# A change to a kernel

A Trainium2 kernel in raw Bass. Each change is traced through the code before it is run; then its result is given, and at the end why.

## The inputs

From the reference program:

~~~python
D_MODEL = 1024
BATCH = 1
SEQ = 256
DEPTH = 1
HEAD_DIM = 64
A_HEADS = 4
B_HEADS = 4
C_HEADS = 8
C_KV_HEADS = 2
A_W = A_HEADS * HEAD_DIM
B_W = B_HEADS * HEAD_DIM
C_QW = C_HEADS * HEAD_DIM
C_KVW = C_KV_HEADS * HEAD_DIM
N_BRANCH = 3
IN_SIZES = (A_W, A_W, A_W, B_W, B_W, B_W, B_HEADS, C_QW, C_KVW, C_KVW, D_MODEL, D_MODEL, D_MODEL)
IN_COLS = sum(IN_SIZES)
MOBA_BLOCK = 256
MOBA_TOPK = 3
Q_BLOCK = 128
WINDOW = 128
NUM_BUCKETS = 32
MAX_DISTANCE = 4096
D_FF = 2816
CONV_WIDTH = 3
EPS = 1e-6
NEG = -1e30
SCALE = HEAD_DIM ** -0.5
MEM_LEN = 256
D_MIX = D_MODEL
D_RWKV = D_MIX // 2
D_CONV = D_MIX - D_RWKV
RWKV_HEAD = 64
RWKV_HEADS = D_RWKV // RWKV_HEAD
CONV_WIDTH_2 = 31
DECAY_LORA = 64
AAA_LORA = 64
MV_LORA = 32
GATE_LORA = 128
XA_HEADS = 4
XA_HEAD_DIM = D_MODEL // XA_HEADS
D_FF_2 = -(-8 * D_MODEL // (3 * 256)) * 256
RMS_EPS = 1e-6
LN_EPS = 1e-5
GN_EPS = 64e-5
DECAY_SCALE = math.exp(-0.5)
N_RWKV_COLS = 3 * D_RWKV + DECAY_LORA + AAA_LORA + GATE_LORA
def setup_inputs(seed=0):
    out = dict(first_inputs(seed))
    for name, value in second_inputs(seed + 1).items():
        if name != "x":
            out[name + "_2"] = value
    return out
def setup_inputs(seed=0):
    import zlib
    import numpy as np
    out = dict(_drawn_inputs(seed))
    spreads = {}
    factors = {'sinks': 3.041, 'conv_b': 2.691, 'conv_ln_b_2': 4.463, 'k_k_2': 7.708, 'lnx_b_2': 5.841}
    for name, (base, spread) in spreads.items():
        noise = np.random.default_rng([zlib.crc32(name.encode()), seed]).standard_normal(out[name].shape)
        drawn = base * np.exp(spread * noise) if base else spread * noise
        out[name] = __import__('jax').numpy.asarray(drawn.astype(out[name].dtype))
    for name, factor in factors.items():
        out[name] = (out[name] * factor).astype(out[name].dtype)
    return out
~~~

## The kernel

This version passes the check below. Parts that the changes do not touch are left out, as marked.

~~~python
import math
from contextlib import ExitStack
import numpy as np
import concourse.bass as bass
from concourse import mybir
F32 = mybir.dt.float32
F32R = mybir.dt.float32r
ALU = mybir.AluOpType
ACT = mybir.ActivationFunctionType
AX = mybir.AxisListType
P = 128
T = 256
TT = T // P
D = 1024
KD = D // P
HD = 64
D_FF = 2816
FT = D_FF // P
PAIRS = FT // 2
# ... lines 20 to 24 left out
CHUNK = 64
CHUNKS = T // CHUNK
TAPS = 31
# ... lines 28 to 33 left out
MEM_A, MEM_B, MEM_C = 2, 5, 1
# ... lines 35 to 38 left out
FIRST_SLAB, _n = {}, 0
for _name, _count in STAGE_SLABS:
    FIRST_SLAB[_name] = _n
# ... lines 42 to 46 left out
FIRST_UNIT, _n = {}, 0
for _name, _count in STAGE_UNITS:
    FIRST_UNIT[_name] = _n
    _n += _count
UNIT_SIGNAL, _others = {}, 0
for _name, _count in STAGE_UNITS:
    for _i in range(_count):
# ... lines 54 to 59 left out
        if _slab is None:
            _others += 1
# ... lines 62 to 68 stand in the diff
for _name, _count in VEC_PARTS:
    VEC[_name] = _n
    _n += _count
# ... lines 72 to 77 stand in the diff
LEVELS = 6
# ... lines 79 to 93 stand in the diff
    MASKS[_name] = (_n, _count)
# ... lines 95 to 104 left out
MEM_DONE, _n = {}, 0
# ... lines 106 to 108 left out
def gate_place(i):
    stage = "gates_" + "abc"[i // 4]
    return FIRST_SLAB[stage] + i % 4, FIRST_UNIT[stage] + i % 4
def mem_place(i):
    stage, j = ("mem_a", i) if i < MEM_A else ("mem_b", i - MEM_A) if i < MEM_A + MEM_B else ("mem_c", i - MEM_A - MEM_B)
    return FIRST_SLAB[stage] + j, FIRST_UNIT[stage] + j + (stage == "mem_b" and j >= 2)
# ... lines 115 to 121 stand in the diff
    "dve_step",
# ... lines 123 to 134 left out
    "gc_ready", "gsq_ready", "gvar_ready", "grs_ready", "ginv_ready", "gb_ready", "gain_ready", "y_final",
# ... lines 136 to 143 stand in the diff
    def do(self, instruction):
        instruction.then_inc(self.semaphore, 1)
        self.count += 1
    def settle(self):
        if self.turn is None:
            self.engine.wait_ge(self.semaphore, self.count)
        else:
            self.engine.wait_ge(self.semaphore, self.turn * self.per_turn + self.count)
def build(nc, x_in, mem_in, weights, fb_w, pairs_vec, vec_in, rows_in, masks_in, late_in, onehot_in, table_in,
          row_small, lora_in, bias_scratch, out):
    with ExitStack() as ctx:
        def sb(name, shape, dt=F32, where=ctx):
            return where.enter_context(nc.sbuf_tensor(name, shape, dt))
        sems = {name: ctx.enter_context(nc.semaphore(name)) for name in SEMAPHORES}
        raw_in = [ctx.enter_context(nc.semaphore(f"raw_in_{s}")) for s in range(RAW)]
        out_freed = [sems["out_freed_0"], sems["out_freed_1"]]
        ps = ctx.enter_context(nc.psum_tensor("ps", [P, 8, 512], F32))
# ... lines 161 to 164 left out
        xn = sb("xn", [P, TT, D])
        shared = ExitStack()
        hT_hi = sb("hT_hi", [P, KD, T], F32R, shared)
        hT_lo = sb("hT_lo", [P, KD, T], F32R, shared)
        shared.close()
        tok = sb("tok", [P, 3, TT, 512])
# ... lines 171 to 176 stand in the diff
        stat = sb("stat", [P, 64])
# ... lines 178 to 202 left out
        hTm_hi = sb("hTm_hi", [P, KD, T], F32R)
        hTm_lo = sb("hTm_lo", [P, KD, T], F32R)
        feed = ExitStack()
# ... lines 206 to 212 stand in the diff
        glu = sb("glu", [P, 4, TAPS - 1 + T], F32, rwkv)
# ... lines 214 to 258 left out
        def bank(b):
            return ps[:, b, :]
        def banks(b, count):
            return ps[:, b:b + count, :].rearrange("p a n -> p (a n)")
        ident, ones_head, ones_all = m("ident"), m("ones_head"), m("ones_all")
        block = ctx.enter_context(nc.Block())
# ... lines 265 to 276 stand in the diff
                for s in range(RAW):
                    sp.wait_ge(sems["lo_ready"], turn * RAW + (s + 1))
                    src = weights[bass.ds(turn * RAW + (RAW + s), 1)].rearrange("a p n -> (a p) n")
                    sp.dma_start(raw[:, s, :], src).then_inc(raw_in[s], 16)
            for n in range((turns + 1) * RAW, SLABS):
# ... lines 282 to 301 stand in the diff
            pool.wait_ge(sems["bias_rows_out"], 32)
            for first, width in ((0, 2 * P), (2 * P, P)):
                src = bass.AP(bias_scratch.tensor, 0, [[1, P], [BIAS_ROW, 12], [1, width]])
                pool.dma_start(bias[:, :, first:first + width], src).then_inc(sems["bias_in"], 16)
            pool.wait_ge(sems["cum_row_ready"], 1)
            pool.dma_start(bias_scratch[12:16, 0:T], forget[:, 3, :]).then_inc(sems["cum_row_out"], 16)
# ... lines 308 to 321 stand in the diff
                                        taps.unsqueeze(2).broadcast_to([P, TAPS, 32]), ALU.mult)\
                    .then_inc(sems["taps_ready"], 1)
            pool.wait_ge(sems["x_ready"], X_READY["ln_f"] + TT)
# ... lines 325 to 337 stand in the diff
                    act.wait_ge(sems["slab_used"], n - SPLIT + 1 + SLABS_PER_TURN * turn)
                A(w_hi[:, n % SPLIT, :], raw[:, n % RAW, :], ACT.Copy).then_inc(sems["hi_ready"], 1)
            def splits(last):
# ... lines 341 to 353 stand in the diff
                    A(stat[:, 4 * q + TT + t:4 * q + TT + t + 1], stat[:, 4 * q + t:4 * q + t + 1], ACT.Sqrt,
# ... lines 355 to 367 stand in the diff
                return bank(u % 2)
            def evacuated(u, instruction):
# ... lines 370 to 380 stand in the diff
            act.wait_ge(sems["bias_ps_ready"], 1)
            A(bias_row[0:4, 0, :], ps[0:4, 6, 0:BIAS_ROW], ACT.Copy).then_inc(sems["bias_row_ready"], 1)
            A(bias_row[0:8, 1, :], ps[0:8, 7, 0:BIAS_ROW], ACT.Copy).then_inc(sems["bias_row_ready"], 1)
            n0, u0 = FIRST_SLAB["qkv"], FIRST_UNIT["qkv"]
# ... lines 385 to 412 left out
            def outputs(g):
                for o in (2 * g, 2 * g + 1):
                    act.wait_ge(sems["pv_ready"], o + 1)
                    A(oT_hi[:, o, :], ps[:, 6 + o % 2, 0:T], ACT.Copy).then_inc(sems["oT_hi_ready"], 1)
# ... lines 417 to 419 left out
            splits(n0 + 4)
# ... lines 421 to 426 stand in the diff
                for i in range(3 * g + 3, 3 * g + 6):
# ... lines 428 to 449 left out
                A(hT_hi[:, k, :], mg[:, k, :], ACT.Copy).then_inc(sems["hT_hi_ready"], 1)
# ... lines 451 to 453 left out
            sumsq("ln2", lambda t: x[:, t, :], x_tile("w_o"))
# ... lines 455 to 459 left out
            def up_pair(p, turn=0):
# ... lines 461 to 464 left out
                        act.wait_ge(sems["g_lo_ready"], p - 1 + 2 * turn)
# ... lines 466 to 474 left out
                A(ub[:, p % 2, 0, :, :], ub[:, p % 2, 0, :, :], ACT.Silu).then_inc(sems["silu_ready"], 1)
# ... lines 476 to 483 left out
            n_d, n_a = FIRST_SLAB["down"], FIRST_SLAB["mem_a"]
            splits(n_d + 3)
# ... lines 486 to 493 stand in the diff
                    dst, src = kmT[:, 2 * i:2 * i + 2, :].rearrange("p a n -> p (a n)"), unit(u)
# ... lines 495 to 507 stand in the diff
                for c, (dst, mu) in enumerate(tiles):
                    A(dst, src[:, c * T:(c + 1) * T], ACT.Copy, scale=omu[:, mu:mu + 1])\
                        .then_inc(sems["shift_base"], 1)
            def conv_out():
                act.wait_ge(sems["conv_mm"], 1)
                for i in range(4):
                    A(partial[:, i, :], bank(4 + i), ACT.Copy).then_inc(sems["conv_evac"], 1)
# ... lines 515 to 549 left out
                    A(rwide("P"), rwide("P"), ACT.Exp, scale=-DECAY_SCALE).then_inc(sems["decay_ready"], 1)
# ... lines 551 to 603 left out
                A(hT_hi[:, t, :], cacc[:, t, :], ACT.Copy).then_inc(sems["hT_hi_ready"], 1)
# ... lines 605 to 610 left out
            def acc_tile(name):
                return lambda t: (act.wait_ge(sems["acc_ready"], ACCS[name] + 1) if t == 0 else
                                  act.wait_ge(sems["slab_used"], ACC_END[name]))
            memory_until("gc")
            for t in range(4):
                act.wait_ge(sems["y_final"], t // 2 + 1)
                A(hT_hi[:, 4 + t, :], rt("kk", t), ACT.Copy).then_inc(sems["hT_hi_ready"], 1)
            splits(FIRST_SLAB["out2"] + 3)
# ... lines 619 to 627 stand in the diff
                splits(n0 + i + 1)
                evacuated(u0 + i, A(q2T[:, 2 * i:2 * i + 2, :].rearrange("p a n -> p (a n)"), unit(u0 + i), ACT.Copy,
                                    scale=(D // 4) ** -0.5))
            def cross_exps(h):
                act.wait_ge(sems["xnegmax"], h + 1)
                for qt in range(TT):
                    col = 2 * h + qt
                    A(xs[:, h, qt, :], ps[:, 2 + h % 2, qt * T:(qt + 1) * T], ACT.Exp, bias=cst[:, 8 + col:9 + col],
                      accum_out=cst[:, 16 + col:17 + col]).then_inc(sems["xprobs"], 1)
# ... lines 637 to 640 left out
                        .then_inc(sems["hT_hi_ready"], 1)
# ... lines 642 to 654 left out
            sumsq("y3", lambda t: banks(4 + 2 * t, 2), acc_tile("wo2"))
            sumsq("g4", lambda t: x[:, t, :], x_tile("y3"))
# ... lines 657 to 662 left out
                    act.wait_ge(sems["g_lo_ready"], PAIRS + p - 1 + 2 * turn)
# ... lines 664 to 679 left out
            sumsq("y5", lambda t: banks(4 + 2 * t, 2), acc_tile("down2"))
        @block.vector
        def _(dve):
            V = nc.vector
            step = Steps(dve, sems["dve_step"])
# ... lines 685 to 689 left out
            def splits(last):
                while next_slab[0] <= min(last, SLABS - 1):
                    split(next_slab[0])
                    next_slab[0] += 1
            def do(instruction):
                step.do(instruction)
            def settle():
                step.settle()
# ... lines 698 to 705 left out
            def inverse_rms(name, t):
                q = STATS[name]
                rms = stat[:, 4 * q + TT + t:4 * q + TT + t + 1]
                dve.wait_ge(sems["rms_ready"], TT * q + t + 1)
# ... lines 710 to 738 stand in the diff
                .then_inc(sems["fb_split"], 1)
            n0 = FIRST_SLAB["qkv"]
# ... lines 741 to 794 left out
            dve.wait_ge(sems["bias_in"], 32)
# ... lines 796 to 801 left out
            V.tensor_tensor_scan(out=forget[:, 3, :], data0=m("ones_all")[0:4, 0:1].broadcast_to([4, T]), data1=forget[:, 2, :],
                                 initial=0.0, op0=ALU.mult, op1=ALU.add).then_inc(sems["cum_row_ready"], 1)
# ... lines 804 to 875 left out
                        dve.wait_ge(sems["acc_ready"], ACCS[name] + 1)
                    else:
                        dve.wait_ge(sems["slab_used"], ACC_END[name])
                    V.tensor_tensor(x[:, t, :], x[:, t, :], banks(4 + 2 * t, 2), ALU.add).then_inc(sems["x_ready"], 1)
# ... lines 880 to 887 left out
                    .then_inc(sems["g_lo_ready"], 1)
# ... lines 889 to 923 left out
            next_slab[0] = FIRST_SLAB["down"] + 2
# ... lines 925 to 944 stand in the diff
# ... lines 945 to 990 left out
                        do(V.tensor_tensor_scan(out=rt("P", t), data0=m("scan"), data1=rt("w", t), initial=0.0,
                                                op0=ALU.mult, op1=ALU.add))
# ... lines 993 to 1012 left out
                    do(V.tensor_copy(pc[:, :, :], r4("P")[:, :, CHUNK - 1:T:CHUNK]))
# ... lines 1014 to 1155 left out
            for half in range(2):
                span = slice(half * 512, half * 512 + 512)
                dve.wait_ge(sems["gb_ready"], half + 1)
# ... lines 1159 to 1164 left out
            for t in range(4):
# ... lines 1166 to 1178 stand in the diff
            splits(FIRST_SLAB["wq"])
            fill_normed("g2")
            splits(FIRST_SLAB["wo2"])
# ... lines 1182 to 1188 left out
            def cross_low(h):
                dve.wait_ge(sems["hT_hi_ready"], KD * FILL["xa"] + 2 * h + 2)
# ... lines 1191 to 1193 left out
            for h in range(4):
# ... lines 1195 to 1202 left out
                if h >= 1:
                    cross_low(h - 1)
            cross_low(3)
            splits(FIRST_SLAB["gu2"])
            add_normed("y3", "wo2", 2)
            normed("g4")
            fill_normed("g4")
            def gu_pair(p, turn=0):
                n, u = FIRST_SLAB["gu2"] + 2 * p, FIRST_UNIT["gu2"] + 2 * p
# ... lines 1212 to 1222 left out
                gu_pair(2, turn)
# ... lines 1224 to 1230 stand in the diff
            def slab(n, turn=0):
                pe.wait_ge(sems["lo_ready"], n + 1 + SLABS_PER_TURN * turn)
                return w_hi[:, n % SPLIT, :], w_lo[:, n % SPLIT, :]
            def used(instruction):
                instruction.then_inc(sems["slab_used"], 1)
            def bank_free(u, turn=0):
                if u >= 2:
                    pe.wait_ge(out_freed[u % 2], u // 2 + 2 * turn)
            def operand(fill, k):
                pe.wait_ge(sems["hT_lo_ready"], KD * fill + k + 1)
            def three(dst, left, right, first, last):
                mm(dst, left[0], right[0], start=first, stop=False)
                mm(dst, left[0], right[1], start=False, stop=False)
                return mm(dst, left[1], right[0], start=False, stop=last)
            def features(n, u, fill, turn=0, tiles=2, between=None):
                bank_free(u, turn)
                hi, lo = slab(n, turn)
                for c in range(tiles):
                    if c and between:
                        between()
                    for k in range(KD):
                        if fill is not None and c == 0:
                            operand(fill, k)
                        w = slice(k * T + c * P, k * T + (c + 1) * P)
                        last = three(ps[:, u % 2, c * T:(c + 1) * T], (hi[:, w], lo[:, w]),
                                     (hT_hi[:, k, :], hT_lo[:, k, :]), k == 0, k == KD - 1)
# ... lines 1257 to 1273 stand in the diff
                    hi, lo = slab(n0 + i)
                    ready(i)
                    for t in range(TT):
# ... lines 1277 to 1285 left out
                        elif i == count - 1:
                            last.then_inc(sems["acc_ready"], 1)
            def token_narrow(n, u, first, width, between=None):
                hi, lo = slab(n)
                at = 0 if width == T else T
                for t in range(TT):
                    if t and between:
                        between()
                    for k in range(KD):
                        w = slice(k * T + first, k * T + first + width)
                        last = three(ps[:, u % 2, at + t * width:at + (t + 1) * width],
                                     [part[:, k, t * P:(t + 1) * P] for part in (hT_hi, hT_lo)],
# ... lines 1298 to 1304 stand in the diff
                .then_inc(sems["bias_ps_ready"], 1)
            n0, u0 = FIRST_SLAB["qkv"], FIRST_UNIT["qkv"]
            def qkv_slab(i, between=None):
                if i in (2, 5):
                    bank_free(u0 + i)
                    used(token_narrow(n0 + i, u0 + i, 0, T, between))
# ... lines 1311 to 1318 stand in the diff
                for k in range(KD):
                    w = slice(4 * k, 4 * k + 4)
                    last = three(ps[0:4, 6, 0:T], (fbw_hi[:, w], fbw_lo[:, w]), (hT_hi[:, k, :], hT_lo[:, k, :]),
# ... lines 1322 to 1327 stand in the diff
                    last = mm(ps[:, 2, 4 * t:4 * t + 4], forget[:, 3, t * P:(t + 1) * P], ident[0:4, 0:4], start=True,
# ... lines 1329 to 1335 left out
                    qtile, ktile = {"A": (pair, 2 + pair), "B": (4 + pair, 6 + pair), "C": (8 + 2 * (g - 2) + pair, 12)}[kind]
# ... lines 1337 to 1418 left out
            pe.wait_ge(sems["oT_lo_ready"], 8)
# ... lines 1420 to 1440 stand in the diff
                bank_free(u)
                hi, lo = slab(n)
                for c in range(2):
                    for k in range(KD):
                        part = slice(c * P, (c + 1) * P)
                        if i < 4:
                            w = slice(k * T + c * P, k * T + (c + 1) * P)
                            left, right = (hi[:, w], lo[:, w]), (hTm_hi[:, k, :], hTm_lo[:, k, :])
                        else:
                            w = slice(k * T, (k + 1) * T)
                            left, right = (hTm_hi[:, k, part], hTm_lo[:, k, part]), (hi[:, w], lo[:, w])
                        last = three(ps[:, u % 2, c * T:(c + 1) * T], left, right, k == 0, k == KD - 1)
                        if c == 1 and k == KD - 1:
                            used(last)
# ... lines 1455 to 1464 stand in the diff
                for i, (rows, j) in enumerate(((slice(0, 64), 0), (slice(64, 128), 0), (slice(0, 128), 1))):
# ... lines 1466 to 1505 left out
                last.then_inc(sems["conv_sum"], 1)
# ... lines 1507 to 1513 stand in the diff
                    pe.wait_ge(sems["kksq_ready"], 1)
# ... lines 1515 to 1669 left out
            def out_ready(i):
                if i == 1:
                    pe.wait_ge(sems["ginv_ready"], 1)
# ... lines 1673 to 1685 stand in the diff
# ... lines 1686 to 1713 left out
            for h in range(4):
# ... lines 1715 to 1717 left out
# ... lines 1718 to 1725 stand in the diff
    same = j // CHUNK == i // CHUNK
    parts = {"ident": j == i, "ones_head": same, "ones_all": np.ones((P, P))}
# ... lines 1728 to 1742 left out
    masks, late = (np.concatenate([parts[name] for name, _ in names], axis=1).astype(np.float32)
                   for names in (MASK_PARTS, LATE_PARTS))
# ... lines 1745 to 1753 left out
def kernel(**inputs):
# ... lines 1755 to 1765 left out
    up, gu = columns(v["w_up"][0]), columns(v["w_gu_2"][0])
# ... lines 1767 to 1778 left out
# ... lines 1779 to 1788 stand in the diff
# ... lines 1789 to 1791 left out
    masks, late, onehot = shape_constants()
# ... lines 1793 to 1804 left out
~~~

## The check

Each version is built for the chip and then run in the instruction-level simulator with its race detector on. The run must end, and the outputs must be finite and agree with the reference within bounds. A version can fail by a data race, a semaphore race, a deadlock, NaN or inf, wrong values, a read of memory that it has not written, or a refusal by the build. The simulator fills memory that was never written with NaN and refuses most reads of bytes that still belong to an earlier tile.

## Change 1, to the kernel above

~~~diff
--- before.py
+++ after.py
@@ -62,7 +62,7 @@
             UNIT_SIGNAL[FIRST_UNIT[_name] + _i] = ("out_ready", _others)
         else:
             UNIT_SIGNAL[FIRST_UNIT[_name] + _i] = ("slab_used", FIRST_SLAB[_name] + _slab + 1)
-VEC_PARTS = (("ln1", 8), ("ln2", 8), ("g0", 8), ("g2", 8), ("g4", 8), ("mem_g", 8), ("mu", 14),
+VEC_PARTS = (("mem_g", 8), ("mu", 14),
              ("tap", TAPS * 4), ("conv_b", 4), ("ln_g", 4), ("ln_b", 4), ("w0", 4), ("a0", 4),
              ("k_k", 4), ("k_a", 4), ("r_k", 4), ("lnx_g", 4), ("lnx_b", 4), ("b_f", 1))
 VEC, _n = {}, 0
@@ -72,6 +72,7 @@
 VECS = _n
 FILL = {"ln1": 0, "merged": 1, "ln2": 2, "mem": 3, "g0": 4, "mixed": 5, "g2": 6, "xa": 7, "g4": 8}
 TRANSPOSED = ("ln1", "ln2", "mem", "g0", "g2", "g4")
+NORM_GAINS = ("ln1", "ln2", "g0", "g2", "g4")
 STATS = {"ln1": 0, "ln2": 1, "mem": 2, "ln_f": 3, "g0": 4, "y1": 5, "g2": 6, "y3": 7, "g4": 8, "y5": 9}
 ACCS = {"w_o": 0, "down": 1, "out2": 2, "wo2": 3, "down2": 4}
 X_READY = {"w_o": 0, "down": 2, "ln_f": 4, "y1": 6, "y3": 8, "y5": 10}
@@ -79,15 +80,15 @@
 PE_TILES = 2
 TAP_GROUPS = 4
 TAPS_PER_GROUP = 8
-MASK_PARTS = (("ident", P), ("ones_head", P), ("ones_all", P), ("strict_st", CHUNK),
-              ("incl_st", CHUNK), ("ident_st", CHUNK), ("scan", T), ("eps", 1), ("ln_eps", 1), ("gn_eps", 1),
+MASK_PARTS = (("ident", P), ("eps", 1), ("ln_eps", 1), ("gn_eps", 1), ("ones_head", P), ("ones_all", P),
+              ("strict_st", CHUNK), ("incl_st", CHUNK), ("ident_st", CHUNK), ("scan", T),
               ("level0_t", CHUNK), *((f"level{i}", CHUNK) for i in range(LEVELS)),
               ("causal", 384))
 MASKS, _n = {}, 0
 for _name, _count in MASK_PARTS:
     MASKS[_name] = (_n, _count)
     _n += _count
-MASK_COLS = _n
+MASK_COLS, MASKS_FIRST = _n, P + 3
 LATE_PARTS = (("ident32", 32), ("heads", 32), ("center", P), ("spread", 4 * P))
 LATE_AT = _n = MASKS["causal"][0]
 for _name, _count in LATE_PARTS:
@@ -115,7 +116,7 @@
 ACC_END = {name: FIRST_SLAB[name] + dict(STAGE_SLABS)[name] for name in ACCS}
 HEAD_GROUPS = (("A", 0), ("B", 4), ("C", 8), ("C", 12))
 SEMAPHORES = (
-    "consts_in", "masks_ready", "x_in", "small_in", "bias_rows_out", "bias_in", "row_gain_in", "mem_in", "y_out",
+    "consts_in", "masks_ready", "x_in_0", "x_in_1", "small_in", "bias_rows_out", "bias_in", "row_gain_in", "norm_gain_in", "more_masks", "stat_set", "mem_in", "y_out",
     "hi_ready", "lo_ready", "slab_used",
     "out_ready", "out_freed_0", "out_freed_1", "acc_ready",
     "sumsq_ready", "rms_ready", "xn_ready", "xt_ready", "hT_hi_ready", "hT_lo_ready", "x_ready",
@@ -136,8 +137,8 @@
     "xs_ready", "xnegmax", "xprobs", "xnorm", "xpT_ready",
     "xpT_evac", "xpv_ready",
 )
-def transposed_bank(name, k):
-    return k // 2 if name == "mem" else 2 + k // 2 % 2
+def transposed_half(t, half):
+    return 2 + 2 * t + half
 class Steps:
     def __init__(self, engine, semaphore):
         self.engine, self.semaphore, self.count, self.turn, self.per_turn = engine, semaphore, 0, None, 0
@@ -171,6 +172,7 @@
         state = sb("state", [P, 2, 4, HD])
         spare = sb("spare", [P, 512])
         row_gain = sb("row_gain", [P, D])
+        pvec = sb("pvec", [P, PAIRS, 16])
         masks = sb("masks", [P, MASK_WIDTH])
         vec = sb("vec", [P, VECS])
         omu = sb("omu", [P, 14])
@@ -206,7 +208,7 @@
         gT_hi = sb("gT_hi", [P, FT, T], F32R, feed)
         gT_lo = sb("gT_lo", [P, FT, T], F32R, feed)
         ub = sb("ub", [P, 2, 2, 2, T], F32, feed)
-        pvec = sb("pvec", [P, PAIRS, 16], F32, feed)
+        norm_gain = sb("norm_gain", [P, D], F32, feed)
         feed.close()
         rwkv = ExitStack()
         rw = sb("rw", [P, 12, 4 * T], F32, rwkv)
@@ -265,12 +267,8 @@
         @block.sync
         def _(sp):
             for t in range(TT):
-                sp.dma_start(x[:, t, :], x_in[0, t * P:(t + 1) * P, :]).then_inc(sems["x_in"], 16)
+                sp.dma_start(x[:, t, :], x_in[0, t * P:(t + 1) * P, :]).then_inc(sems[f"x_in_{t}"], 16)
             for n in range(RAW):
-                if n == 0:
-                    sp.wait_ge(sems["x_in"], 16 * TT)
-                if n == 1:
-                    sp.wait_ge(sems["masks_ready"], 16)
                 sp.dma_start(raw[:, n, :], weights[n]).then_inc(raw_in[n], 16)
             turns = SLABS // RAW - 1
             with sp.Fori(0, turns) as turn:
@@ -282,20 +280,27 @@
                 sp.wait_ge(sems["lo_ready"], n - RAW + 1)
                 sp.dma_start(raw[:, n % RAW, :], weights[n]).then_inc(raw_in[n % RAW], 16)
             for t in range(TT):
-                sp.wait_ge(sems["x_ready"], X_READY["y5"] + t + 1)
-                sp.dma_start(out[0, t * P:(t + 1) * P, :], x[:, t, :]).then_inc(sems["y_out"], 16)
-            sp.wait_ge(sems["y_out"], 16 * TT)
+                for half in range(2):
+                    cols = slice(half * 512, half * 512 + 512)
+                    sp.wait_ge(sems["x_ready"], X_READY["y5"] + 2 * t + half + 1)
+                    sp.dma_start(out[0, t * P:(t + 1) * P, cols], x[:, t, cols]).then_inc(sems["y_out"], 16)
+            sp.wait_ge(sems["y_out"], 32 * TT)
         @block.gpsimd
         def _(pool):
-            pool.dma_start(vec[:, :], vec_in).then_inc(sems["consts_in"], 16)
+            def load_norm_gain(name):
+                n = 4 + NORM_GAINS.index(name)
+                pool.dma_start(norm_gain[:, :], rows_in[n].partition_broadcast(P)).then_inc(sems["norm_gain_in"], 16)
+            load_norm_gain("ln1")
             for src, dst in ((fb_w, fbw[:, :]), (onehot_in, onehot[:, :, :]), (table_in, table[:, :]),
                              (row_small.partition_broadcast(P), small[:, :])):
                 pool.dma_start(dst, src).then_inc(sems["small_in"], 16)
+            pool.dma_start(vec[:, :], vec_in).then_inc(sems["consts_in"], 16)
+            pool.dma_start(masks[:, MASKS_FIRST:MASK_COLS], masks_in[:, MASKS_FIRST:MASK_COLS])\
+                .then_inc(sems["more_masks"], 16)
             def load_row_gain(n, free_after):
                 if free_after:
                     pool.wait_ge(sems["x_ready"], free_after)
                 pool.dma_start(row_gain[:, :], rows_in[n].partition_broadcast(P)).then_inc(sems["row_gain_in"], 16)
-            load_row_gain(0, 0)
             pool.wait_ge(sems["bias_row_ready"], 2)
             pool.dma_start(bias_scratch[0:4, :], bias_row[0:4, 0, :]).then_inc(sems["bias_rows_out"], 16)
             pool.dma_start(bias_scratch[4:12, :], bias_row[0:8, 1, :]).then_inc(sems["bias_rows_out"], 16)
@@ -308,14 +313,17 @@
             pool.wait_ge(sems["cum_row_out"], 16)
             src = bass.AP(bias_scratch.tensor, 12 * BIAS_ROW, [[0, P], [BIAS_ROW, 4], [1, T]])
             pool.dma_start(sc[:, 1, :, P:384], src).then_inc(sems["cum_in"], 16)
-            pool.wait_ge(sems["x_ready"], X_READY["w_o"] + TT)
+            load_row_gain(0, 0)
             pool.dma_start(pvec[:, :, :], pairs_vec).then_inc(sems["pvec_in"], 16)
+            pool.wait_ge(sems["slab_used"], FIRST_SLAB["w_o"])
+            load_norm_gain("ln2")
             pool.wait_ge(sems["xt_ready"], 4 * (TRANSPOSED.index("ln2") + 1))
+            load_norm_gain("g0")
             for t in range(TT):
                 pool.dma_start(xn[:, t, :], mem_in[0, t * P:(t + 1) * P, :]).then_inc(sems["mem_in"], 16)
             pool.dma_start(masks[:, LATE_AT:LATE_AT + LATE_COLS], late_in).then_inc(sems["late_in"], 16)
             pool.wait_ge(sems["late_in"], 16)
-            pool.wait_ge(sems["x_ready"], X_READY["down"] + TT)
+            pool.wait_ge(sems["g_lo_ready"], PAIRS)
             for t in range(PE_TILES):
                 taps = vec[:, VEC["tap"] + t:VEC["tap"] + 4 * TAPS:4]
                 nc.gpsimd.tensor_tensor(tap_diag[t], m("ident32").unsqueeze(1).broadcast_to([P, TAPS, 32]),
@@ -325,13 +333,17 @@
             pool.dma_start(lora_w[:, :, :], lora_in).then_inc(sems["lora_in"], 16)
             pool.wait_ge(sems["lora_out"], 3)
             load_row_gain(1, 0)
+            pool.wait_ge(sems["hT_lo_ready"], KD * FILL["mixed"] + 4)
+            load_norm_gain("g2")
             load_row_gain(2, X_READY["y1"] + TT)
+            pool.wait_ge(sems["xn_ready"], TT * (TRANSPOSED.index("g2") + 1))
+            load_norm_gain("g4")
             load_row_gain(3, X_READY["y3"] + TT)
         @block.scalar
         def _(act):
             A = nc.scalar.activation
             next_slab = [0]
-            act.dma_start(masks[:, 0:MASK_COLS], masks_in).then_inc(sems["masks_ready"], 16)
+            act.dma_start(masks[:, 0:MASKS_FIRST], masks_in[:, 0:MASKS_FIRST]).then_inc(sems["masks_ready"], 16)
             def split(n, turn=0):
                 act.wait_ge(raw_in[n % RAW], 16 * (n // RAW + 1) + 16 * turn)
                 if n >= SPLIT:
@@ -341,13 +353,16 @@
                 while next_slab[0] <= min(last, SLABS - 1):
                     split(next_slab[0])
                     next_slab[0] += 1
-            def sumsq(name, src, waits=None):
+            def sumsq(name, src, waits=None, between=None):
                 q = STATS[name]
                 for t in range(TT):
+                    if t and between:
+                        between()
                     if waits:
                         waits(t)
-                    A(ub[:, 1, :, :, :].rearrange("p a b n -> p (a b n)") if name == "mem" else xn[:, t, :], src(t), ACT.Square,
-                      accum_out=stat[:, 4 * q + t:4 * q + t + 1]).then_inc(sems["sumsq_ready"], 1)
+                    unused = (ub[:, 1, :, :, :].rearrange("p a b n -> p (a b n)") if name == "mem" else
+                              banks(2, 2) if name[0] == "y" else xn[:, t, :])
+                    A(unused, src(t), ACT.Square, accum_out=stat[:, 4 * q + t:4 * q + t + 1]).then_inc(sems["sumsq_ready"], 1)
                     if name == "ln1":
                         act.wait_ge(sems["masks_ready"], 16)
                     act.wait_ge(sems["sumsq_ready"], TT * q + t + 1)
@@ -355,13 +370,20 @@
                       scale=1.0 / D, bias=m("eps")).then_inc(sems["rms_ready"], 1)
             def x_tile(name):
                 return lambda t: act.wait_ge(sems["x_ready"], X_READY[name] + t + 1)
-            def fill_normed(name):
-                z, col = TRANSPOSED.index(name), VEC["mem_g" if name == "mem" else name]
-                dst = hTm_hi if name == "mem" else hT_hi
+            def fill_memory():
+                z, col = TRANSPOSED.index("mem"), VEC["mem_g"]
                 for k in range(KD):
                     act.wait_ge(sems["xt_ready"], 4 * z + k // 2 + 1)
-                    A(dst[:, k, :], ps[:, transposed_bank(name, k), k % 2 * T:k % 2 * T + T], ACT.Copy,
+                    A(hTm_hi[:, k, :], ps[:, k // 2, k % 2 * T:k % 2 * T + T], ACT.Copy,
                       scale=vec[:, col + k:col + k + 1]).then_inc(sems["hT_hi_ready"], 1)
+            def fill_normed(name, tiles=range(TT)):
+                z = TRANSPOSED.index(name)
+                for t in tiles:
+                    for half in range(2):
+                        act.wait_ge(sems["xt_ready"], 4 * z + 2 * t + half + 1)
+                        A(hT_hi[:, 4 * half:4 * half + 4, t * P:(t + 1) * P],
+                          bank(transposed_half(t, half)).rearrange("p (k n) -> p k n", k=4), ACT.Copy)\
+                            .then_inc(sems["hT_hi_ready"], 2)
             def unit(u, turn=0):
                 signal, count = UNIT_SIGNAL[u]
                 act.wait_ge(sems[signal], count + 4 * turn)
@@ -370,11 +392,12 @@
                 instruction.then_inc(out_freed[u % 2], 1)
             def wait_unit(u):
                 act.wait_ge(out_freed[u % 2], u // 2 + 1)
-            act.wait_ge(sems["x_in"], 16 * TT)
-            sumsq("ln1", lambda t: x[:, t, :])
+            act.wait_ge(sems["stat_set"], 1)
+            A(stat[:, 61:62], stat[:, 60:61], ACT.Sqrt)
+            sumsq("ln1", lambda t: x[:, t, :], lambda t: act.wait_ge(sems[f"x_in_{t}"], 16))
+            fill_normed("ln1", (0,))
             splits(0)
-            act.wait_ge(sems["consts_in"], 16)
-            fill_normed("ln1")
+            fill_normed("ln1", (1,))
             splits(1)
             act.wait_ge(sems["small_in"], 64)
             A(fbw_hi[:, :], fbw[:, :], ACT.Copy).then_inc(sems["fb_hi"], 1)
@@ -421,6 +444,7 @@
             act.wait_ge(sems["z_ready"], 1)
             A(forget[:, 1, :], forget[:, 1, :], ACT.Exp).then_inc(sems["e_ready"], 1)
             act.wait_ge(sems["e_ready"], 1)
+            act.wait_ge(sems["more_masks"], 16)
             A(forget[:, 1, :], forget[:, 1, :], ACT.Ln, bias=m("ones_all")[0:4, 0:1]).then_inc(sems["log1p_ready"], 1)
             for g in range(2):
                 exps(g, (0, 1))
@@ -486,8 +510,8 @@
             act.wait_ge(sems["mem_in"], 32)
             sumsq("mem", lambda t: xn[:, t, :])
             splits(n_d + 6)
-            fill_normed("mem")
-            splits(n_a + MEM_A - 1)
+            fill_memory()
+            splits(n_a)
             def memory_out(i):
                 u = mem_place(i)[1]
                 if i < 4:
@@ -495,13 +519,13 @@
                 else:
                     dst, src = vm[:, :, (i - 4) * T:(i - 3) * T], unit(u).rearrange("p (t n) -> p t n", t=TT)
                 evacuated(u, A(dst, src, ACT.Copy))
-            sumsq("ln_f", lambda t: x[:, t, :], x_tile("down"))
+            sumsq("ln_f", lambda t: x[:, t, :], x_tile("down"), lambda: splits(n_a + 1))
             sumsq("g0", lambda t: x[:, t, :], x_tile("ln_f"))
-            memory_out(0)
-            splits(FIRST_SLAB["in2"])
+            for i in range(MEM_A - 1):
+                memory_out(i)
+                splits(n_a + i + 2)
             fill_normed("g0")
-            for i in range(1, MEM_A):
-                memory_out(i)
+            memory_out(MEM_A - 1)
             splits(FIRST_SLAB["in2"] + 1)
             def mix_base(u, tiles):
                 src = unit(u)
@@ -619,9 +643,8 @@
             splits(FIRST_SLAB["mem_c"])
             sumsq("y1", lambda t: banks(4 + 2 * t, 2), acc_tile("out2"))
             sumsq("g2", lambda t: x[:, t, :], x_tile("y1"))
-            for i in range(8 - MEM_C, 8):
-                memory_out(i)
             splits(FIRST_SLAB["wq"])
+            memory_out(7)
             fill_normed("g2")
             n0, u0 = FIRST_SLAB["wq"], FIRST_UNIT["wq"]
             for i in range(4):
@@ -710,29 +733,43 @@
                 do(V.reciprocal(rms, rms))
                 settle()
                 return rms
-            def normed(name, src=None):
+            def normed(name):
                 for t in range(TT):
-                    V.tensor_scalar(xn[:, t, :], (x if src is None else src)[:, t, :], inverse_rms(name, t), None,
-                                    ALU.mult).then_inc(sems["xn_ready"], 1)
-            def fill_normed(name):
-                z, col = FILL[name], VEC["mem_g" if name == "mem" else name]
-                low, high = (hTm_lo, hTm_hi) if name == "mem" else (hT_lo, hT_hi)
+                    inverse = inverse_rms(name, t)
+                    dve.wait_ge(sems["norm_gain_in"], 16 * (NORM_GAINS.index(name) + 1))
+                    V.scalar_tensor_tensor(out=xn[:, t, :], in0=x[:, t, :], scalar=inverse, in1=norm_gain[:, :],
+                                           op0=ALU.mult, op1=ALU.mult).then_inc(sems["xn_ready"], 1)
+            def fill_normed(name, tiles=range(TT)):
+                for t in tiles:
+                    for half in range(2):
+                        dve.wait_ge(sems["hT_hi_ready"], KD * FILL[name] + 4 * t + 2 * half + 2)
+                        ks, cols = slice(4 * half, 4 * half + 4), slice(t * P, (t + 1) * P)
+                        V.tensor_tensor(hT_lo[:, ks, cols], bank(transposed_half(t, half)).rearrange("p (k n) -> p k n", k=4),
+                                        hT_hi[:, ks, cols].bitcast(F32), ALU.subtract).then_inc(sems["hT_lo_ready"], 2)
+            def normed_memory():
+                for t in range(TT):
+                    V.tensor_scalar(xn[:, t, :], xn[:, t, :], inverse_rms("mem", t), None, ALU.mult)\
+                        .then_inc(sems["xn_ready"], 1)
+            def fill_memory():
+                z, col = FILL["mem"], VEC["mem_g"]
                 for k in range(KD):
                     if k % 2 == 0:
                         dve.wait_ge(sems["hT_hi_ready"], KD * z + k + 2)
-                    V.scalar_tensor_tensor(out=low[:, k, :], in0=ps[:, transposed_bank(name, k), k % 2 * T:k % 2 * T + T],
-                                           scalar=vec[:, col + k:col + k + 1], in1=high[:, k, :].bitcast(F32),
+                    V.scalar_tensor_tensor(out=hTm_lo[:, k, :], in0=ps[:, k // 2, k % 2 * T:k % 2 * T + T],
+                                           scalar=vec[:, col + k:col + k + 1], in1=hTm_hi[:, k, :].bitcast(F32),
                                            op0=ALU.mult, op1=ALU.subtract).then_inc(sems["hT_lo_ready"], 1)
             def fill_low(fill, k, src):
                 dve.wait_ge(sems["hT_hi_ready"], KD * fill + k + 1)
                 V.tensor_tensor(hT_lo[:, k, :], src, hT_hi[:, k, :].bitcast(F32), ALU.subtract)\
                     .then_inc(sems["hT_lo_ready"], 1)
+            V.memset(stat[:, 60:61], 1.0).then_inc(sems["stat_set"], 1)
             normed("ln1")
+            fill_normed("ln1", (0,))
             splits(0)
+            fill_normed("ln1", (1,))
+            splits(1)
             dve.wait_ge(sems["consts_in"], 16)
-            dve.wait_ge(sems["masks_ready"], 16)
-            fill_normed("ln1")
-            splits(1)
+            dve.wait_ge(sems["more_masks"], 16)
             do(V.tensor_scalar(omu[:, :], vec[:, VEC["mu"]:VEC["mu"] + 14], -1.0, 1.0, ALU.mult, ALU.add))
             dve.wait_ge(sems["fb_hi"], 1)
             V.tensor_tensor(fbw_lo[:, :], fbw[:, :], fbw_hi[:, :].bitcast(F32), ALU.subtract)\
@@ -925,20 +962,21 @@
             g_low(0, PAIRS - 1)
             n_d, n_a = FIRST_SLAB["down"], FIRST_SLAB["mem_a"]
             splits(n_d + 4)
-            normed("mem", xn)
+            normed_memory()
             splits(n_d + 6)
-            fill_normed("mem")
+            fill_memory()
             splits(n_a)
             add_acc("down")
-            splits(n_a + MEM_A - 1)
             dve.wait_ge(sems["row_gain_in"], 16)
             for t in range(TT):
+                if t:
+                    splits(n_a + 1)
                 V.scalar_tensor_tensor(out=x[:, t, :], in0=x[:, t, :], scalar=inverse_rms("ln_f", t),
                                        in1=row_gain[:, :], op0=ALU.mult, op1=ALU.mult).then_inc(sems["x_ready"], 1)
-            do(V.memset(glu[:, :, 0:TAPS - 1], 0.0))
             normed("g0")
             splits(FIRST_SLAB["in2"])
             fill_normed("g0")
+            do(V.memset(glu[:, :, 0:TAPS - 1], 0.0))
             n0, u0 = FIRST_SLAB["in2"], FIRST_UNIT["in2"]
             splits(n0 + 1)
             next_tap = [0]
@@ -1166,13 +1204,21 @@
                 dve.wait_ge(sems["y_final"], t // 2 + 1)
                 fill_low(FILL["mixed"], 4 + t, rt("kk", t))
             splits(n_o + 2)
-            def add_normed(name, acc, gain):
+            def add_normed(name, acc, gain, between=None, parts=1):
                 dve.wait_ge(sems["row_gain_in"], 16 * (gain + 1))
                 for t in range(TT):
-                    do(V.scalar_tensor_tensor(out=xn[:, t, :], in0=banks(4 + 2 * t, 2), scalar=inverse_rms(name, t),
-                                              in1=row_gain[:, :], op0=ALU.mult, op1=ALU.mult))
-                    settle()
-                    V.tensor_tensor(x[:, t, :], x[:, t, :], xn[:, t, :], ALU.add).then_inc(sems["x_ready"], 1)
+                    if t == 0:
+                        dve.wait_ge(sems["acc_ready"], ACCS[acc] + 1)
+                    else:
+                        dve.wait_ge(sems["slab_used"], ACC_END[acc])
+                    do(V.tensor_tensor(xn[:, t, :], banks(4 + 2 * t, 2), row_gain[:, :], ALU.mult))
+                    if t and between:
+                        between()
+                    inverse = inverse_rms(name, t)
+                    for part in range(parts):
+                        cols = slice(part * D // parts, (part + 1) * D // parts)
+                        V.scalar_tensor_tensor(out=x[:, t, cols], in0=xn[:, t, cols], scalar=inverse, in1=x[:, t, cols],
+                                               op0=ALU.mult, op1=ALU.add).then_inc(sems["x_ready"], 1)
             splits(FIRST_SLAB["mem_c"])
             add_normed("y1", "out2", 1)
             normed("g2")
@@ -1224,7 +1270,7 @@
             next_slab[0] = FIRST_SLAB["down2"] + 1
             g_low(1, PAIRS - 1)
             splits(SLABS - 1)
-            add_normed("y5", "down2", 3)
+            add_normed("y5", "down2", 3, parts=2)
         @block.tensor
         def _(pe):
             mm = nc.tensor.matmul
@@ -1257,17 +1303,40 @@
                 return last
             def unit_done(instruction):
                 instruction.then_inc(sems["out_ready"], 1)
-            def transposes(name, tiles=range(KD)):
+            def transposes(name, t):
                 z = TRANSPOSED.index(name)
-                pe.wait_ge(sems["xn_ready"], TT * (z + 1))
-                for k in tiles:
-                    if k >= 4 and k % 2 == 0 and name != "mem":
-                        operand(FILL[name], k - 3)
+                pe.wait_ge(sems["xn_ready"], TT * z + t + 1)
+                for half in range(2):
+                    for k in range(4):
+                        last = nc.tensor.transpose(ps[:, transposed_half(t, half), k * P:(k + 1) * P],
+                                                   xn[:, t, (4 * half + k) * P:(4 * half + k + 1) * P], ident)
+                    last.then_inc(sems["xt_ready"], 1)
+            def transpose_memory():
+                pe.wait_ge(sems["xn_ready"], TT * (TRANSPOSED.index("mem") + 1))
+                for k in range(KD):
                     for t in range(TT):
-                        last = nc.tensor.transpose(ps[:, transposed_bank(name, k), k % 2 * T + t * P:k % 2 * T + (t + 1) * P],
+                        last = nc.tensor.transpose(ps[:, k // 2, k % 2 * T + t * P:k % 2 * T + (t + 1) * P],
                                                    xn[:, t, k * P:(k + 1) * P], ident)
                     if k % 2:
                         last.then_inc(sems["xt_ready"], 1)
+            def features_by_token(n, u, name, between):
+                bank_free(u)
+                hi, lo = slab(n)
+                for t in range(TT):
+                    if t:
+                        between()
+                    cols = slice(t * P, (t + 1) * P)
+                    for c in range(2):
+                        for k in range(KD):
+                            if c == 0 and k % 4 == 0:
+                                operand(FILL[name], 4 * t + k // 2 + 1)
+                            w = slice(k * T + c * P, k * T + (c + 1) * P)
+                            last = three(ps[:, u % 2, c * T + t * P:c * T + (t + 1) * P], (hi[:, w], lo[:, w]),
+                                         (hT_hi[:, k, cols], hT_lo[:, k, cols]), k == 0, k == KD - 1)
+                return last
+            def first_slab(stage, name):
+                transposes(name, 0)
+                used(features_by_token(FIRST_SLAB[stage], FIRST_UNIT[stage], name, lambda: transposes(name, 1)))
             def token_products(name, left, ready):
                 n0, count = FIRST_SLAB[name], dict(STAGE_SLABS)[name]
                 for i in range(count):
@@ -1298,7 +1367,8 @@
                                      (hi[:, w], lo[:, w]), k == 0, k == KD - 1)
                 return last
             pe.wait_ge(sems["masks_ready"], 16)
-            transposes("ln1")
+            transposes("ln1", 0)
+            transposes("ln1", 1)
             pe.wait_ge(sems["small_in"], 64)
             mm(ps[0:4, 6, 0:BIAS_ROW], table[:, 0:4], onehot[:, 0, :], start=True, stop=True)
             mm(ps[0:8, 7, 0:BIAS_ROW], table[:, 4:12], onehot[:, 1, :], start=True, stop=True)\
@@ -1311,8 +1381,10 @@
                 elif i == 6:
                     features(n0 + i, u0 + i, None, tiles=1)
                     used(token_narrow(n0 + i, u0 + i, P, P))
+                elif i == 0:
+                    used(features_by_token(n0, u0, "ln1", lambda: None))
                 else:
-                    used(features(n0 + i, u0 + i, FILL["ln1"] if i == 0 else None, between=between))
+                    used(features(n0 + i, u0 + i, None, between=between))
             def forget_gates():
                 pe.wait_ge(sems["fb_split"], 1)
                 pe.wait_ge(sems["bias_row_ready"], 2)
@@ -1322,6 +1394,7 @@
                                  k == 0, k == KD - 1)
                 last.then_inc(sems["fb_ready"], 1)
             def forget_sums():
+                pe.wait_ge(sems["more_masks"], 16)
                 pe.wait_ge(sems["cum_row_ready"], 1)
                 pe.wait_ge(sems["scores_freed"], 2)
                 for t in range(TT):
@@ -1420,21 +1493,20 @@
             project(2)
             hT = (hT_hi, hT_lo)
             token_products("w_o", hT, lambda i: operand(FILL["merged"], 2 * i + 1))
-            transposes("ln2")
-            def feed_loop(name, fill):
+            def feed_loop(name, norm):
                 n0, u0 = FIRST_SLAB[name], FIRST_UNIT[name]
-                for j in range(2):
-                    used(features(n0 + j, u0 + j, fill if j == 0 else None))
+                first_slab(name, norm)
+                used(features(n0 + 1, u0 + 1, None))
                 with pe.Fori(0, (PAIRS - 1) // 2) as turn:
                     for j in range(2, 6):
                         used(features(n0 + j, u0 + j, None, turn))
             gT = (gT_hi, gT_lo)
-            feed_loop("up", FILL["ln2"])
+            feed_loop("up", "ln2")
             def down_ready(i):
                 if i == 5:
                     for u in (FIRST_UNIT["mem_a"] - 2, FIRST_UNIT["mem_a"] - 1):
                         pe.wait_ge(out_freed[u % 2], u // 2 + 1)
-                    transposes("mem")
+                    transpose_memory()
                 pe.wait_ge(sems["g_lo_ready"], i + 1)
             def memory_slab(i):
                 n, u = mem_place(i)
@@ -1455,10 +1527,13 @@
                         yield
             token_products("down", gT, down_ready)
             operand(FILL["mem"], KD - 1)
-            for i in range(MEM_A):
-                for _ in memory_slab(i):
-                    pass
-            transposes("g0")
+            def memory_slabs(first, last, name):
+                for i in range(first, last):
+                    for j, _ in enumerate(memory_slab(i)):
+                        if name and i == last - 1 and j == 7:
+                            transposes(name, 0)
+                            transposes(name, 1)
+            memory_slabs(0, MEM_A, "g0")
             def loras():
                 pe.wait_ge(sems["lora_in"], 16)
                 pe.wait_ge(sems["lora_ready"], 2)
@@ -1507,7 +1582,9 @@
             n0, u0 = FIRST_SLAB["in2"], FIRST_UNIT["in2"]
             pe.wait_ge(sems["late_in"], 16)
             for i in range(11):
-                used(features(n0 + i, u0 + i, FILL["g0"] if i == 0 else None))
+                if i == 0:
+                    operand(FILL["g0"], KD - 1)
+                used(features(n0 + i, u0 + i, None))
                 if i == 2:
                     loras()
                 elif i == 6:
@@ -1673,13 +1750,11 @@
                     spread(2, "gb_ready")
                 operand(FILL["mixed"], 2 * i + 1)
             token_products("out2", hT, out_ready)
-            for i in range(8 - MEM_C, 8):
-                for _ in memory_slab(i):
-                    pass
-            transposes("g2")
+            memory_slabs(7, 8, None)
             n0, u0 = FIRST_SLAB["wq"], FIRST_UNIT["wq"]
-            for i in range(4):
-                used(features(n0 + i, u0 + i, FILL["g2"] if i == 0 else None))
+            first_slab("wq", "g2")
+            for i in range(1, 4):
+                used(features(n0 + i, u0 + i, None))
             for u in (u0 + 2, u0 + 3):
                 pe.wait_ge(out_freed[u % 2], u // 2 + 1)
             def cross_scores(h):
@@ -1718,8 +1793,7 @@
                 if h < 3:
                     cross_transposes(h + 1)
             token_products("wo2", hT, lambda i: operand(FILL["xa"], 7))
-            transposes("g4")
-            feed_loop("gu2", FILL["g4"])
+            feed_loop("gu2", "g4")
             token_products("down2", gT, lambda i: pe.wait_ge(sems["g_lo_ready"], PAIRS + i + 1))
 def shape_constants():
     j, i = np.arange(P)[:, None], np.arange(P)[None, :]
@@ -1779,10 +1853,10 @@
     pairs_vec = taps.reshape(4, 2, PAIRS, 2, P).transpose(4, 2, 1, 3, 0).reshape(P, PAIRS, 16)
     gains = v["norm_gains_2"][0]
     vec = np.concatenate([a.reshape(-1, P) for a in (
-        v["ln1"], v["ln2"], gains[0], gains[2], gains[4], v["mem_norm_g_2"], v["mu_first_2"], v["conv_w_2"][0],
+        v["mem_norm_g_2"], v["mu_first_2"], v["conv_w_2"][0],
         v["conv_b_2"], v["conv_ln_g_2"], v["conv_ln_b_2"], v["w0_2"], v["a0_2"], v["k_k_2"], v["k_a_2"],
         v["r_k_2"], v["lnx_g_2"], v["lnx_b_2"], np.pad(v["b_f"][0], (0, P - 4)))]).T
-    rows_vec = np.stack([v["ln_f"], gains[1], gains[3], gains[5]])
+    rows_vec = np.stack([v["ln_f"], gains[1], gains[3], gains[5], v["ln1"][0], v["ln2"][0], gains[0], gains[2], gains[4]])
     rel = v["rel_bias"]
     table = np.concatenate([np.concatenate([rel[:, 0:4], rel[:, 4:][:, pair_order]], axis=1),
                             np.ones((1, 12), np.float32)])
~~~

### Trace

1. Hunks in order.
- `VEC_PARTS` loses five gains; `NORM_GAINS` indexes `rows_vec` rows 4 to 8.
- `MASK_PARTS` is reordered; `MASKS_FIRST` = 131 covers `ident` and the three eps columns.
- New semaphores: `x_in_0/1`, `norm_gain_in`, `more_masks`, `stat_set`.
- `transposed_half` gives banks 2,3 (t=0) and 4,5 (t=1).
- `pvec` leaves the `feed` scope; `norm_gain` [P, D] enters it after `ub`.
- SP: the waits before the `raw` loads go; the output leaves in four halves.
- Pool: five `load_norm_gain` calls; `row_gain` 0 and `pvec` load earlier; `tap_diag` is gated on `g_lo_ready`.
- ACT: `sumsq` scratch in banks 2,3 for "y" names; `fill_normed` by token half; a dummy Sqrt; reordered splits and `memory_out`.
- DVE: `normed` reads `norm_gain`; the `glu` memset moves later; `add_normed` is rewritten.
- PE: `transposes(name, t)`, `features_by_token`, `first_slab`, `memory_slabs`.
- Host: `vec` and `rows_vec` follow the new layout.

2. Fill counts. `xt_ready` gains 4 per name, `hT_hi_ready` and `hT_lo_ready` 4 × 2 = 8 = KD, as `FILL` needs. For ln1, DVE waits for hi 2, 4, 6, 8. PE's `operand(fill, 4*t + k//2 + 1)` waits for lo 2 (t=0,k=0), 4 (k=4), 6 and 8 (t=1), each exactly the half read. SP waits `x_ready` 11, 12, 13, 14; `parts=2` supplies four increments from 10; `y_out` ends at 64 = `32 * TT`. The counts agree.

3. Bank `u % 2` groups in `features_by_token`. The order is (t0,c0), (t0,c1), (t1,c0), (t1,c1), each group of 24 matmuls closed before the next `start`. The Trainium skill page "PSUM — Partial Sum Buffer" states that a first matmul clears written-bits over the bank but leaves data, so finished groups keep their sums. The transposes in between go to banks 4,5.

4. Start. ACT waits `stat_set` before reading `stat[:, 60:61]`, and `x_in_t` before each Square. `norm_gain_in` 16 is met only by ln1, since the ln2 load stands behind `slab_used`. Does ACT's `splits(0)` between the tiles block? It needs `raw_in[0]`, issued by SP without waits. PE does both transposes before `slab(n0)`. `more_masks` is waited on by DVE, by ACT before Ln and by PE in `forget_sums`; other PE mask readers in attention are left out. Do banks 4,5 reach attention while DVE still reads them? Later PE work follows `operand` lo 8. No cycle here.

5. ln2. Do transposes into banks 4,5 hit the w_o accumulator? `transposes("ln2", 1)` waits `xn_ready` 4, raised after `add_acc` read banks 4 to 7 earlier in DVE's queue, through `x_ready`, `rms_ready`. Is the ln2 load safe against `normed("ln1")`? `slab_used` ≥ `FIRST_SLAB["w_o"]` follows it by the PE chain. The g0 load waits `xt_ready` 8, after `xn_ready` 4, so both ln2 reads are done and the 32 count is unambiguous. The `mem_in` loads into `xn` wait on the same value.

6. Placement of `norm_gain`. `feed.close()` frees the scope and `rwkv` reuses it. Per partition: `gT_hi` 22528, `gT_lo` 22528, `ub` 8192, so `norm_gain` holds bytes 53248 to 57344. `rw` is 12 × 1024 × 4 = 49152; `glu` is 4 × 286 × 4 = 4576, bytes 49152 to 53728 if it follows directly. The overlap is 480 bytes: `glu[:, 3, 166:286]`, since row 3 starts at 52584. The padding `glu[:, 3, 0:30]` ends at 52704, inside `ub`. The next tensor after `glu` also lies over `norm_gain`; its declaration is left out.

7. g0 against those tenants. The g0 gain lands during "up" and is read in `normed("g0")`. Which overlapping writes come before that? The `glu` memset now follows `fill_normed("g0")`, and the `glu` body comes from in2 slabs behind `operand(FILL["g0"], KD - 1)`. `tap_diag` is written after `g_lo_ready` ≥ 11, and `lora_w` after `x_ready` 6, neither ordered behind `normed("g0")`. Their addresses are not printed, so an overlap cannot be shown. Is `tap_diag` safe from `gT`? PE still reads `gT` in "down" after `g_lo_ready` 11, where the removed wait `x_ready` 4 covered all of it. If `tap_diag` aliases `gT` that is a race; the declaration of `tap_diag` is left out.

8. g2 load. It waits `hT_lo_ready` ≥ 8×5 + 4 = 44, the low halves of the conv outputs, so the readers of `glu` upstream of `cacc` are done. It also follows `lora_out` 3. Anything else over bytes 53728 to 57344 still in use during the group norm (`y_final` comes later) is undecidable here. The g4 load waits `xn_ready` ≥ 2 × 5 = 10, both g2 reads. Cross-attention tensors could share those bytes; again unprinted. `load_row_gain(2)` waits `x_ready` 8, after the y1 reads of `row_gain`.

9. Down to g0, deadlock test with n_a. ACT: `splits(n_a)`, ln_f t0, `splits(n_a+1)`, ln_f t1, g0 sums, `memory_out(0)`, `splits(n_a+2)`, fill, `memory_out(1)`. DVE: `splits(n_a)`, `add_acc`, ln_f t0, `splits(n_a+1)`, ln_f t1, `normed("g0")`, `splits(in2)`, fill. PE: memory slab 0, then slab 1 with transposes after the eighth `yield`. ACT's split of n_a+2 waits `slab_used` n_a+3−SPLIT; with SPLIT ≥ 2 only slab 0 is needed, which PE finishes before the transposes. `memory_out(1)` follows the fill, and PE finishes slab 1 without it. No cycle appears.

10. Transposes inside the open slab. They write banks 2 to 5 while the group sits in bank `u % 2`; j=7 is also the end of c=0 if the `yield` is per k, whose guard is left out. Banks 2,3 last held the memory transposes, released by `operand(FILL["mem"], KD - 1)`; banks 4,5 were read by `add_acc("down")` upstream of `xn_ready`.

11. `add_normed`. DVE now reads `banks(4 + 2*t, 2)` after `acc_ready`, and ACT's `sumsq` reads the same banks after the same wait in `acc_tile`. Before, DVE's read stood behind `inverse_rms`, hence behind `rms_ready` and ACT's Square. Now the `tensor_tensor` comes first and `inverse_rms` after it. For y1, t=0: both engines wait `acc_ready` ≥ 3, then ACT reads banks 4,5 and DVE reads banks 4,5. Does any wait order them? ACT waits only `acc_tile`; DVE waits `row_gain_in` and `acc_ready`; `splits(FIRST_SLAB["mem_c"])` on both precedes either read. For t=1 both wait `slab_used` ≥ `ACC_END`, and DVE's `rms_ready` wait for t=0 covers only ACT's t=0 Square, so banks 6,7 are shared the same way. The Trainium skill page "PSUM — Partial Sum Buffer" states that two engines on one bank and quadrant collide, reads against reads included. The pair is unordered in y1, y3 and y5.

12. Rest of `add_normed`. The write of `xn` is settled by `settle()` in `inverse_rms`, which counts the earlier `do`. The arithmetic (acc × gain) × inverse + x equals the former one. ACT's scratch moved to banks 2,3, fp32, so `xn` has one writer; the last users of banks 2,3 before out2 and wo2 are partly left out. ACT's later g2 Square into `xn[:, t]` waits `x_ready`, after DVE's read.

13. Weighing. Counts and values hold and no cycle was found. The printed fault is step 11: ScalarE and VectorE released by one semaphore onto the same PSUM banks, on every schedule, first at y1 on banks 4,5. The aliasing questions of steps 7 and 8 would come earlier but rest on unprinted addresses, and would also be races. The doubt is whether the detector reports a read against a read. The forecast is a PSUM bank conflict.

Verdict before the run: it fails with a data race (chance of passing: 30 in 100).

### Result

The version failed with a data race.

~~~text
PsumBankConflict: PSUM bank conflict (core 0): Activation READ(ps) and the earlier DVE READ(ps) both use PSUM bank 4, partitions 0-31, and nothing orders them: the earlier instruction is DVE instruction #543 and engine Activation is only synchronized with DVE instructions through #541.
Prior Instruction I-2160 : DVE TensorTensor wait:S[acc_ready]>=3 out=[dt.float32@xn_set:[[2048, 128], [1, 1024]]] in=[dt.float32@ps_set+2048:[[4096, 128], [1, 1024]], dt.float32@row_gain_set:[[1024, 128], [1, 1024]]] op=AluOpType.mult  update:S[dve_step]++1
Current Instruction I-897 : ACT Activation wait:S[acc_ready]>=3 out=[dt.float32@ps_set+1024:[[4096, 128], [1, 1024]], dt.float32@stat_set+20:[[64, 128], [1, 1]]] in=[dt.float32@ps_set+2048:[[4096, 128], [1, 1024]], 0, 1, 0] func=ActivationFunctionType.Square  update:S[sumsq_ready]++1
~~~

## Trying a fix

Step 11 found this fault: DVE instruction #543 is the `TensorTensor` in `add_normed` at y1, and I-897 is the ACT Square, both released by `acc_ready` ≥ 3 onto bank 4. A repair orders them per tile; a `sumsq_ready` wait in `add_normed` serves y1, y3 and y5.

~~~diff
--- before.py
+++ after.py
@@ -1212,4 +1212,5 @@
                     else:
                         dve.wait_ge(sems["slab_used"], ACC_END[acc])
+                    dve.wait_ge(sems["sumsq_ready"], TT * STATS[name] + t + 1)
                     do(V.tensor_tensor(xn[:, t, :], banks(4 + 2 * t, 2), row_gain[:, :], ALU.mult))
                     if t and between:
~~~

The count `TT * STATS[name] + t + 1` is the one that ACT itself awaits before its Sqrt, so each Square is finished before DVE reads that tile's banks. The Square waits for the accumulator, not for this DVE read, so no cycle appears. The gain multiply still precedes the wait for `rms_ready`. What remains is the Square's scratch in banks 2 and 3 and the g4 gain over unprinted cross-attention tensors, which the first stop may have hidden. Chance of passing: 82 in 100.

The patched version passed the check.

The run confirms that the new wait orders DVE's read behind ACT's Square; the patched version passed the check and was not run on a chip. The patch cures the fault and adds no more order than these banks need: it gives up only the overlap of the two reads. The older waits on `acc_ready` and `slab_used` become redundant and do no harm. The same line serves y1, y3 and y5; no run tested these uses apart.

## Why change 1 failed

The Trainium skill page "PSUM — Partial Sum Buffer" gives the rule: two engines on one bank and quadrant at the same time collide, reads against reads included. A chip raises `PSUM_COLLISION` whenever the two overlap, and colliding readers mostly get wrong data (not run). Before the change DVE's read took `scalar=inverse_rms(name, t)`, whose wait on `rms_ready` put it behind the Sqrt and hence the Square.

The trace in hindsight. Step 11 decided it, with the shared wait and the lost ordering through `inverse_rms`. One aside is false: step 1 says `row_gain` 0 loads earlier, but the diff moves `load_row_gain(0, 0)` later, behind the `cum_in` load; only `pvec` moves earlier. Step 10 says that the guard of the `yield` is left out, but the `yield` is printed: the line numbers put it directly after `used(last)`, and its indentation puts it in the body of `for k in range(KD)`. It is therefore reached once per k, and `j == 7` is the end of c=0. Step 13 says that the aliasing questions of steps 7 and 8 would come earlier, but the g4 load of step 8 waits for `xn_ready` ≥ 10 and so comes after y1. The verdict does not rest on any of these.

The result settles step 13's doubt: the detector reports a read against a read. Steps 6 to 8 rested on left-out declarations (the places of `tap_diag`, `lora_w` and the cross-attention tensors; that of `glu` is printed, directly after `rw`); steps 4 and 12 leaned partly on left-out lines. The patched version leaves all those lines unchanged and passed, so no aliasing race on `tap_diag` or `norm_gain` was reported by the simulator. The failing run stopped before the conflicts on banks 6,7 and in y3 and y5.

To carry over. When a change moves a PSUM read ahead of the wait that used to precede it, list every other engine that reads or writes those banks in the same quadrants and check that a wait, direct or through a chain of waits, orders the two. Sharing the producer's semaphore orders both behind the matmul but not against each other, and two reads of one bank and quadrant collide when they overlap in time.
